# A change to a kernel

A Trainium2 kernel in raw Bass. Each change is traced through the code before it is run; then its result is given, and at the end why.

## The inputs

From the reference program:

~~~python
D_MODEL = 1024
BATCH = 1
SEQ = 512
DEPTH = 2
N_MIXERS = 2
N_MLA = (DEPTH + 1) // 2
N_HGRN = DEPTH // 2
MLA_HEADS = 8
MLA_Q_LORA = 512
MLA_KV_LORA = 256
MLA_NOPE = 128
MLA_ROPE = 64
MLA_V = 128
ROPE_BASE = 10000.0
ATTN_BLOCK = 128
HGRN_HEADS = 8
HGRN_DK = D_MODEL // HGRN_HEADS
HGRN_DV = D_MODEL // HGRN_HEADS
HGRN_CHUNK = 32
D_FF = 4 * D_MODEL
EPS = 1e-6
CHUNK = 64
Q_BLOCK = 128
A_HEADS = 8
A_LAT = 128
IDX_HEADS = 8
IDX_DIM = 64
TOPK_MAX = 256
A_Q_COLS = A_HEADS * A_LAT
A_IN_COLS = A_Q_COLS + A_LAT + IDX_HEADS * IDX_DIM + IDX_DIM + IDX_HEADS
B_HEADS = D_MODEL // 256
B_DK = D_MODEL // B_HEADS
B_DV = 2 * B_DK
B_IN_COLS = 2 * D_MODEL + 2 * (B_HEADS * B_DV)
D_FF_2 = 2816
CONV_W = 3
N_A = (DEPTH + N_MIXERS - 1) // N_MIXERS
N_B = DEPTH // N_MIXERS
_drawn_inputs = setup_inputs
def setup_inputs(seed=0):
    out = dict(first_inputs(seed))
    for name, value in second_inputs(seed + 1).items():
        if name != "x":
            out[name + "_2"] = value
    return out
def setup_inputs(seed=0):
    import zlib
    import numpy as np
    out = dict(_drawn_inputs(seed))
    spreads = {}
    factors = {'hgrn_lb_logits': 7.977,
     'norm_mix_g_2': 3.666,
     'norm_ffn_g_2': 5.184,
     'a_q_g_2': 8.0,
     'a_k_g_2': 8.0,
     'a_iq_g_2': 8.0,
     'a_ik_g_2': 8.0,
     'b_out_g_2': 8.0,
     'f_conv_b_2': 8.0}
    for name, (base, spread) in spreads.items():
        noise = np.random.default_rng([zlib.crc32(name.encode()), seed]).standard_normal(out[name].shape)
        drawn = base * np.exp(spread * noise) if base else spread * noise
        out[name] = __import__('jax').numpy.asarray(drawn.astype(out[name].dtype))
    for name, factor in factors.items():
        out[name] = (out[name] * factor).astype(out[name].dtype)
    return out
~~~

## The kernel

This version passes the check below. Parts that the changes do not touch are left out, as marked.

~~~python
from contextlib import ExitStack
import numpy as np
import concourse.bass as bass
from concourse import mybir
F32 = mybir.dt.float32
F32R = mybir.dt.float32r
I32 = mybir.dt.int32
ALU = mybir.AluOpType
ACT = mybir.ActivationFunctionType
P = 128
T = 512
TB = T // P
D = 1024
DC = D // P
RING = 4
# ... lines 16 to 22 left out
HG_HEADS, HG_CHUNK = 8, 32
HG_N = T // HG_CHUNK
HG_G = P // HG_CHUNK
DSA_HEADS, DSA_LAT, IDX_HEADS, IDX_DIM = 8, 128, 8, 64
# ... lines 27 to 67 left out
class Signal:
    def __init__(self, sem, per=1, credit=0):
        self.sem, self.per, self.credit = sem, per, credit
    def at(self, j, i=0):
        return self.sem, i * self.per + (j + 1 + self.credit)
class Slab:
    def __init__(self, kc, units, parts, across=False):
        self.kc, self.units, self.parts, self.across = kc, units, parts, across
        self.loads = len(parts(0))
class Stage:
    def __init__(self, before, turns, slabs):
        self.turns, self.slabs = turns, slabs
        self.per = sum(s.units for s in slabs)
        assert turns == 1 or (self.per % RING == 0 and len(slabs) % 2 == 0)
        self.base = before.end if before else 0
        self.end = self.base + turns * self.per
        self.slab_base = before.slab_end if before else 0
        self.slab_end = self.slab_base + turns * len(slabs)
        self.loads_base = before.loads_end if before else [0, 0]
        self.loads_per = [0, 0]
        self.first, at = [], 0
        self.loaded_at = []
        for q, s in enumerate(slabs):
            self.first.append(at)
            at += s.units
            self.loads_per[self.slot(q)] += s.loads
            self.loaded_at.append(self.loads_per[self.slot(q)])
        self.loads_end = [b + turns * n for b, n in zip(self.loads_base, self.loads_per)]
        self.before_last = before.slabs[-1].units if before else 0
# ... lines 97 to 112 left out
        last = min(self.before_last, self.slabs[-1].units) if self.turns > 1 else self.before_last
        return i * self.per + self.base - last
def turns(eng, n, body):
# ... lines 116 to 127 left out
def program(nc, x, positions, norm_gains, mla_w_in, mla_q_norm, mla_kv_norm, mla_w_uq, mla_w_ukv, mla_w_o, hgrn_w_in,
# ... lines 129 to 131 left out
    with ExitStack() as ctx:
# ... lines 133 to 136 left out
        def signal(name, per=1, credit=0):
            return Signal(sem(name), per, credit)
# ... lines 139 to 141 left out
        def shared(name, per=1, turns=1):
            s, used = shared_sems.get(name) or (sem(name), 0)
            shared_sems[name] = s, used + per * turns
            return Signal(s, per, used)
        def tile(t, c, width=T):
            return t[:, bass.ds(c * width, width)]
# ... lines 148 to 154 left out
        F = sb("F", 20 * T)
# ... lines 156 to 159 left out
        ident, ones, ones_half = tab["ident"], tab["ones"], tab["ones_half"]
        inv_freq, rope_sign, eps = (tab["small"][:, k:k + 1] for k in range(3))
# ... lines 162 to 170 left out
        iqk_gain = sb("iqk_gain", 1)
# ... lines 172 to 175 left out
        sq = [tile(F, 0), tile(F, 1)]
        log_ms, rstd = tile(F, 2), tile(F, 3)
        tmp = [tile(F, 4), tile(F, 5)]
        psum = [ctx.enter_context(nc.psum_tensor(f"proj{b}", [P, T], F32)) for b in range(RING)]
        aux = [ctx.enter_context(nc.psum_tensor(f"aux{b}", [P, T], F32)) for b in range(4)]
# ... lines 181 to 184 left out
        at = 0
# ... lines 186 to 199 left out
        for name, src in (("dsa_iq", a_iq_g_2), ("dsa_ik", a_ik_g_2)):
# ... lines 201 to 262 left out
        KEYS = (3, 4, 9, 10)
# ... lines 264 to 320 left out
        bank_free = [sem(f"bank_free{b}") for b in range(RING)]
        def raw_view(slot, s):
            if s.across:
                return raw[slot][:, 0:s.kc * T].rearrange("p (k n) -> p k n", k=s.kc)
# ... lines 325 to 327 left out
        FIRST_TABLES = ("small", "ident", "ones")
        FIRST_IN, TABLES_IN = 16 * (1 + len(FIRST_TABLES)), 16 * (len(TABLE_WIDTH) - len(FIRST_TABLES) + 1)
        stored = sem("stored")
        turned = signal("turned")
        x_turned, h_ready = signal("x_turned"), signal("h_ready")
        sq_ready, sq_used = signal("sq_ready"), signal("sq_used")
        log_ready, rstd_ready = signal("log_ready"), signal("rstd_ready")
        setup = signal("setup")
        lb_exp = signal("lb_exp")
        setup_lb_diff = (sem("lb_diff"), 1)
        def log_and_exp(act):
            act.preload_act_table_set("natural_log_exp_and_others")
        class Norm:
            squares = groups_done = 0
            def __init__(self, chunks, turns=1, groups=1, matrix=ones, size=None, bank=aux[0]):
                self.chunks, self.per, self.gper = chunks, chunks * groups, groups
                self.matrix, self.bank, self.size = matrix, bank, size or chunks * P
                self.base, self.gbase = Norm.squares, Norm.groups_done
                Norm.squares += turns * self.per
                Norm.groups_done += turns * groups
            def square(self, act, src, c, g=0, i=0):
                m, n = self.base + g * self.chunks + c, len(sq)
                before = m - n + 1 if c >= n else m - c
                if before > 0:
                    act.wait_ge(sq_used.sem, i * self.per + before)
                act.activation(sq[c % n], src, ACT.Square).then_inc(sq_ready.sem, 1)
            def sum(self, pe, c, g=0, i=0):
                m = self.base + g * self.chunks + c
                if c == 0 and self.gbase + g > 0:
                    pe.wait_ge(log_ready.sem, i * self.gper + self.gbase + g)
                pe.wait_ge(sq_ready.sem, i * self.per + m + 1)
                pe.matmul(self.bank[:], self.matrix[:], sq[c % len(sq)], start=c == 0,
                          stop=c == self.chunks - 1).then_inc(sq_used.sem, 1)
            def sum_tokens(self, pe, c, column, groups):
                m, n = self.base + c, groups.shape[1]
                if c == 0:
                    pe.wait_ge(log_ready.sem, self.gbase)
                pe.wait_ge(sq_ready.sem, m + 1)
                for t in range(0, T, 32):
                    k, there = column(t // P), slice(t % P, t % P + 32)
                    last = pe.matmul(self.bank[there, k:k + n], sq[c % 2][:, t:t + 32], groups, start=True, stop=True)
                last.then_inc(sq_used.sem, 1)
            def root(self, act, g=0, i=0, users=None, to=rstd):
                n = self.gbase + g
                if n > 0:
                    act.wait_ge(rstd_ready.sem, i * self.gper + n)
                act.wait_ge(sq_used.sem, i * self.per + self.base + (g + 1) * self.chunks)
                act.activation(log_ms, self.bank[:], ACT.Ln, bias=eps, scale=1.0 / self.size).then_inc(log_ready.sem, 1)
                act.wait_ge(log_ready.sem, i * self.gper + n + 1)
                if users is not None:
                    act.wait_ge(*users)
                act.activation(to, log_ms, ACT.Exp, scale=-0.5).then_inc(rstd_ready.sem, 1)
            def ready(self, g=0, i=0):
                return rstd_ready.sem, i * self.gper + self.gbase + g + 1
        class AddedNorm(Norm):
            def __init__(self, chunks, total, tiles=None, load=False):
                super().__init__(chunks)
                self.total, self.running, self.tiles, self.load = total, aux[1][:], tiles or sq, load
            def square(self, act, src, c):
                n = len(self.tiles)
                if c == 0 and self.tiles is sq and self.load:
                    log_and_exp(act)
                if self.base > 0 and c == 0:
                    act.wait_ge(sq_used.sem, self.base)
                if c > n:
                    act.wait_ge(sq_used.sem, self.base + c - n)
                act.activation(self.tiles[c % n] if c else self.running, src, ACT.Square).then_inc(sq_ready.sem, 1)
                if c == self.chunks - 1 and self.tiles is not sq and self.load:
                    log_and_exp(act)
            def add(self, dve, c):
                dve.wait_ge(sq_ready.sem, self.base + c + 1)
                if c >= 2:
                    dve.wait_ge(sq_used.sem, self.base + c - 1)
                dve.tensor_tensor(self.running if c < self.chunks - 1 else self.total, self.running,
                                  self.tiles[c % len(self.tiles)], ALU.add).then_inc(sq_used.sem, 1)
            def sum(self, pe):
                if self.gbase > 0:
                    pe.wait_ge(log_ready.sem, self.gbase)
                pe.wait_ge(sq_used.sem, self.base + self.chunks - 1)
                pe.matmul(self.bank[:], ones[:], self.total, start=True, stop=True).then_inc(sq_used.sem, 1)
        class LastDirect(AddedNorm):
            def add(self, dve, c):
                dve.wait_ge(sq_ready.sem, self.base + c + 1)
                if c >= 2:
                    dve.wait_ge(sq_used.sem, self.base + c - 1)
                dve.tensor_tensor(self.running if c < self.chunks - 2 else self.total, self.running,
                                  self.tiles[c % len(self.tiles)], ALU.add).then_inc(sq_used.sem, 1)
            def sum(self, pe):
                if self.gbase > 0:
                    pe.wait_ge(log_ready.sem, self.gbase)
                pe.wait_ge(sq_used.sem, self.base + self.chunks - 2)
                pe.matmul(self.bank[:], ones[:], self.total, start=True, stop=False).then_inc(sq_used.sem, 1)
                pe.wait_ge(sq_ready.sem, self.base + self.chunks)
                pe.matmul(self.bank[:], ones[:], self.tiles[(self.chunks - 1) % len(self.tiles)], start=False,
                          stop=True).then_inc(sq_used.sem, 1)
        class RoundedSum(Norm):
            def __init__(self, turns, size, total, high, low, one):
                super().__init__(RET_DV // P, turns=turns, size=size)
                self.total, self.running = total, aux[1][:]
                self.high, self.low, self.one = high, low, one
                self.high_ready, self.low_ready = shared("sum_high", 1, turns), shared("sum_low", 1, turns)
            def square(self, act, src, c, i):
                if c == 0:
                    act.wait_ge(sq_used.sem, i * self.per + self.base)
                if c == 3:
                    act.wait_ge(sq_used.sem, i * self.per + self.base + 1)
                act.activation(sq[c % 2] if c else self.running, src, ACT.Square).then_inc(sq_ready.sem, 1)
            def add(self, dve, c, i, final):
                dve.wait_ge(sq_ready.sem, i * self.per + self.base + c + 1)
                if c >= 2:
                    dve.wait_ge(sq_used.sem, i * self.per + self.base + c - 1)
                dve.tensor_tensor(self.total if c == final else self.running, self.running, sq[c % 2],
                                  ALU.add).then_inc(sq_used.sem, 1)
            def round(self, act, i):
                act.wait_ge(sq_used.sem, i * self.per + self.base + 3)
                act.copy(self.high, self.total).then_inc(self.high_ready.sem, 1)
            def rest(self, dve, i):
                dve.wait_ge(*self.high_ready.at(0, i))
                dve.tensor_tensor(self.low, self.total, self.high.bitcast(F32), ALU.subtract).then_inc(self.low_ready.sem, 1)
            def sum(self, pe, i):
                pe.wait_ge(log_ready.sem, i * self.gper + self.gbase)
                pe.wait_ge(*self.low_ready.at(0, i))
                pe.matmul(self.bank[:], self.one, self.high, start=True, stop=False)
                pe.matmul(self.bank[:], self.one, self.low, start=False, stop=True).then_inc(sq_used.sem, 1)
            def sum_at_once(self, pe, i):
                pe.wait_ge(log_ready.sem, i * self.gper + self.gbase)
                pe.wait_ge(sq_used.sem, i * self.per + self.base + 2)
                pe.matmul(self.bank[:], ones[:], self.total, start=True, stop=False).then_inc(sq_used.sem, 1)
                pe.wait_ge(sq_ready.sem, i * self.per + self.base + 4)
                pe.matmul(self.bank[:], ones[:], sq[1], start=False, stop=True).then_inc(sq_used.sem, 1)
        class Split:
            def __init__(self, per, turns=1, tiles=tmp):
                self.whole, self.high, self.low = (shared(f"split_{k}", per, turns) for k in ("whole", "hi", "lo"))
                self.tiles = tiles
# ... lines 462 to 486 left out
        def unit(pe, st, j, kc, hi, lo, i=0, k0=0, ready=None):
            open_unit(pe, st, j, i)
            for k in range(kc):
                if ready:
                    pe.wait_ge(*ready(k))
# ... lines 492 to 508 left out
        def unit_pair(pe, st, j, kc, hi, lo, i, ready):
            for u in (j, j + 1):
                open_unit(pe, st, u, i)
                for k in range(kc - 1):
                    if u == j:
                        pe.wait_ge(*ready(k))
                    unit_chunk(pe, st, u, k, kc, hi, lo)
            pe.wait_ge(*ready(kc - 1))
# ... lines 517 to 525 left out
        class LateNorm:
            def __init__(self, gain_name, gain_at, total, tiles=None, load=False):
                self.norm = AddedNorm(DC, total, tiles, load)
                self.high, self.low = shared("late_hi", DC), shared("late_lo", DC)
                self.gain = (gain_name, gain_at)
            def column(self, c):
                return gain(self.gain[0], self.gain[1] + c)
            def act(self, act, h_at, to=rstd):
                for c in range(DC):
                    act.wait_ge(*h_at(c))
                    act.activation(tile(a_hi, c), tile(hT, c), ACT.Identity, bias=zero,
                                   scale=self.column(c)).then_inc(self.high.sem, 1)
# ... lines 538 to 559 left out
        class PostNorm:
            def __init__(self, gain_at, total, load=False):
                self.norm = LastDirect(DC, total, load=load)
                self.scaled, self.added = shared("post_scaled", DC), shared("post_added", DC)
                self.gain_at = gain_at
                self.rstd, self.scaled_in = aux[0][:], aux[3][:]
            def root(self, act):
                self.norm.root(act, to=self.rstd)
            def dve(self, dve, then=None):
                dve.wait_ge(*self.norm.ready())
# ... lines 570 to 573 left out
                        dve.scalar_tensor_tensor(self.scaled_in, tile(acc, c), gain("norm", self.gain_at + c), self.rstd,
                                                 ALU.mult, ALU.mult).then_inc(self.scaled.sem, 1)
# ... lines 576 to 579 left out
        class Attention:
            def __init__(self, heads, turns, scale, pr, pt, following, row_scale=None, chained=False):
                self.heads, self.scale, self.pr, self.pt, self.row_scale = heads, scale, pr, pt, row_scale
                self.following, self.chained = following, chained
                self.n = n = heads * TB
                s = lambda k: shared(f"attn_{k}", n, turns)
                self.scores, self.masked, self.exped, self.inverted, self.normed, self.turned, self.turned_out = (
                    s(k) for k in ("scores", "masked", "exped", "inverted", "normed", "turned", "turned_out"))
                self.biased = s("biased") if row_scale else self.masked
                self.out = shared("attn_out", heads, turns)
                self.out_hi = shared("attn_out_hi", heads, turns)
                self.out_lo = shared("attn_out_lo", heads, turns)
# ... lines 592 to 621 left out
            def dve(self, dve, i, bias, out_lo, out_hi):
                for s in range(self.n + 6):
                    if s < self.n:
                        w, r = self.keys(s), slice(s % RING, s % RING + 1)
                        dve.wait_ge(*self.scores.at(s, i))
                        plain_wait(dve, s % RING)
# ... lines 628 to 646 left out
            def act(self, act, i, out_hi):
                for s in range(self.n + 5):
# ... lines 649 to 653 left out
                    if s < self.n:
                        w, r = self.keys(s), slice(s % RING, s % RING + 1)
                        act.wait_ge(*self.biased.at(s, i))
                        act.activation(self.pr[s % RING][:, 0:w], self.pr[s % RING][:, 0:w], ACT.Exp,
                                       bias=(row_bias if self.row_scale else row_min)[:, r],
                                       scale=self.row_scale(s)[1] if self.row_scale else -1.0,
# ... lines 660 to 670 left out
        pre_mla = LateNorm("norm", 0, tile(F, 12), sq + [tmp[0]] + [tile(F, 8 + k) for k in range(4)], load=True)
# ... lines 672 to 690 left out
        class Mlp:
            def __init__(self, l):
                self.l, self.st = l, st_mlp[l]
                self.pre = LateNorm("norm", 32 * l + 16, tile(F, 8), [tile(F, 10 + k) for k in range(DC - 1)])
                self.split = Split(DC, self.st.turns)
                self.factor, self.factor_ready = tile(F, 6), shared("mlp_factor_ready")
                self.post = PostNorm(32 * l + 24, tile(F, 9))
                self.relu = [aux[2][:], aux[3][:]]
                self.square = [aux[0][:], aux[1][:]]
            def pe(self, pe):
                def block(i, first):
# ... lines 702 to 707 left out
                    for m in range(DC):
                        unit(pe, self.st, DC + m, DC, g_hi, g_lo, i,
                             ready=(lambda k: self.split.low.at(k, i)) if m == 0 else None)
# ... lines 711 to 714 left out
            def act(self, act, h_at):
                self.pre.act(act, h_at)
                act.activation(self.factor, log_ms, ACT.Exp, scale=-1.0).then_inc(self.factor_ready.sem, 1)
                def block(i):
                    for j in range(DC):
                        emptied(act, self.st, j, i)
                        self.split.free(act, j, i)
                        act.activation(self.square[j % 2], self.relu[j % 2],
                                       ACT.Square).then_inc(self.split.whole.sem, 1)
                        act.wait_ge(*self.split.whole.at(j, i))
                        act.copy(tile(g_hi, j), self.square[j % 2]).then_inc(self.split.high.sem, 1)
# ... lines 726 to 761 left out
        class OutProj:
            def __init__(self, st, hi, lo, post):
                self.st, self.hi, self.lo, self.post = st, hi, lo, post
# ... lines 765 to 769 left out
            def pe(self, pe, ready, begun=0):
                if begun:
                    pe.wait_ge(*ready(DC - 1))
# ... lines 773 to 791 left out
        pre_hg = LateNorm("norm", 32, tile(F, 7), [tile(F, 10 + k) for k in range(DC - 1)])
# ... lines 793 to 797 left out
        hg_qdec = tile(F, 19)
        hg_qrel, hg_krel, hg_dec, hg_kdec = hg_e
        hg_state, hg_v, hg_kT, hg_a, hg_gate = tile(acc, 0, 4 * T), tile(acc, 4), tile(acc, 5), tile(acc, 6), tile(acc, 7)
        hg_f_ready, hg_k_ready, hg_logf_ready, hg_b_ready, hg_d_ready, hg_d2_ready = (
            signal(f"hg_{n}_ready") for n in ("f", "k", "logf", "b", "d", "d2"))
        hg_e_ready = signal("hg_e_ready", 4)
        hg_q_ready, hg_sig_ready, hg_gate_ready = (signal(f"hg_{n}_ready") for n in ("q", "sig", "gate"))
        hg_rel_ready, hg_dec_ready = signal("hg_rel_ready", 2), signal("hg_dec_ready", 2)
        hg_cleared = signal("hg_cleared")
        hg_scores, hg_masked = signal("hg_scores"), signal("hg_masked")
        hg_v_turned, hg_v_ready, hg_k_turned, hg_kT_ready = (
            signal(f"hg_{n}") for n in ("v_turned", "v_ready", "k_turned", "kT_ready"))
        hg_u, hg_state_ready = signal("hg_u"), signal("hg_state_ready", HG_N - 1)
        hg_o = signal("hg_o")
        hg_squares, hg_log, hg_rstd = r_square, r_log, r_col
        hg_ytok = tmp[1]
        hg_summed, hg_logged, hg_rooted, hg_scaled, hg_y_turned = (
            signal(f"hg_{n}") for n in ("summed", "logged", "rooted", "scaled", "y_turned"))
        first_halves, half_high = signal("first_halves"), signal("half_high")
        s_hg = Split(1, HG_HEADS)
        post_hg = PostNorm(40, tile(F, 7))
        out_hg = OutProj(st_hg_o, g_hi, g_lo, post_hg)
        mlp.append(Mlp(1))
        pre_dsa = LateNorm("mix", 0, tile(F, 14), [tile(F, 6 + k) for k in range(DC - 1)])
        dsa_factor = tile(F, 15)
        idx_q, idx_k = [tile(F, 6 + c) for c in range(4)], tile(F, 10)
        dsa_cT, dsa_kT, dsa_c = tile(F, 11), tile(F, 12), tile(F, 13)
        dsa_bias = [None, tmp[0], tile(F, 16), tile(F, 17)]
        idx_rel = [tile(F, 18), tile(F, 19), tile(acc, 6), tile(acc, 7)]
        wiT = tile(F, 16)
# ... lines 828 to 834 stand in the diff
        c_turned, c_ready = signal("c_turned"), signal("c_ready")
        wi_ready, wi_scaled = signal("wi_ready"), signal("wi_scaled")
        r_sums, r_ready, r_factors = (signal(n) for n in ("r_sums", "r_ready", "r_factors"))
        rel_ready, rel_taken, rel_scaled, rel_first, rel_added = (
            signal(n) for n in ("rel_ready", "rel_taken", "rel_scaled", "rel_first", "rel_added"))
        dsa_bias_ready = signal("dsa_bias_ready")
        DSA_TURN = 4
        DSA_COLS = DSA_TURN * TB
        n_dq = Norm(DSA_TURN, groups=DSA_HEADS // DSA_TURN, size=DSA_LAT, bank=aux[2])
        q_ln_ready, q_rough_ready = (signal(f"q_{n}_ready", DSA_HEADS // DSA_TURN) for n in ("ln", "rough"))
        q_step = signal("q_step", 5)
        at_dsa = [Attention(DSA_TURN, 1, DSA_SCALE, [tile(F, k) for k in (10, 11, 18, 19)], sq, [st_dsa_o.bank(0)],
# ... lines 847 to 849 left out
        REL = [(b, h) for b in range(1, TB) for h in range(IDX_HEADS)]
        Q0 = 6
        REL_SPLIT = {9: 2, 11: 3}
        class Ffn:
            def __init__(self, l):
                self.l = l
                self.pre = LateNorm("ffn", DC * l, tile(F, 14), load=l == 1)
                self.u = [[tile(F, 6 + 2 * s + r) for r in range(2)] for s in range(2)]
                self.x = [[aux[2 * s + r][:] for r in range(2)] for s in range(2)]
                self.parts = []
                for k, (st, first, size) in enumerate(st_ffn[l]):
                    self.parts.append((st, first, size, Split(size, st.turns), shared("ffn_tap2", 2 * size, st.turns),
                                       shared("ffn_tap1", 2 * size, st.turns), shared("ffn_tap0", 2 * size, st.turns),
                                       shared("ffn_silu", size, st.turns)))
                self.last = st_ffn[l][-1]
            def h_at(self, c):
                st, _, size = self.last
# ... lines 867 to 881 left out
            def act(self, act, h_at):
                self.pre.act(act, h_at)
                l = self.l
                for st, first, size, split, tap2, tap1, tap0, silu in self.parts:
                    def block(i):
                        for j in range(size):
                            for s in range(2):
# ... lines 889 to 891 left out
                                act.activation(u, self.x[s][j % 2], ACT.Identity, bias=conv_col(l, 3, c),
                                               scale=conv_col(l, 2, c)).then_inc(tap2.sem, 1)
# ... lines 894 to 899 left out
            def dve(self, dve, then=None):
                dve.wait_ge(*self.pre.norm.ready())
                l = self.l
                for st, first, size, split, tap2, tap1, tap0, silu in self.parts:
                    def block(i):
# ... lines 905 to 908 left out
                        for j in range(size):
                            for s in range(2):
                                u, x, n = self.u[s][j % 2], self.x[s][j % 2], 2 * j + s
                                bank = arrived(dve, st, n, i)
                                dve.tensor_tensor(x, bank[:], rstd, ALU.mult).then_inc(*taken(st, n))
                                if s == 0 and j >= 1:
                                    rest(j - 1)
                                for k in (1, 0):
                                    back = 2 - k
                                    dve.wait_ge(*(tap2 if k else tap1).at(n, i))
                                    dve.scalar_tensor_tensor(
                                        u[:, back:T], x[:, 0:T - back], conv_col(l, k, i * DC + first + j + s * FF2C),
                                        u[:, back:T], ALU.mult, ALU.add).then_inc((tap1 if k else tap0).sem, 1)
# ... lines 922 to 926 left out
                        for m in range(DC):
                            bank = arrived(dve, st, 2 * size + m, i)
                            dve.tensor_tensor(tile(hT, m), bank[:], tile(hT, m),
                                              ALU.add).then_inc(*taken(st, 2 * size + m))
# ... lines 931 to 963 left out
        def _(sp):
# ... lines 965 to 967 left out
            def row_parts():
                for dst, src in row_loads:
                    sp.dma_start(dst, src).then_inc(rows_in, 16)
# ... lines 971 to 976 left out
            for st in stages:
                def load(i):
                    for q, s in enumerate(st.slabs):
# ... lines 980 to 986 left out
                        for c, n, src in s.parts(i):
                            sp.dma_start(v[:, :, c:c + n], src).then_inc(loaded[st.slot(q)], 16)
# ... lines 989 to 994 left out
        def _(pool):
            pool.wait_ge(first_in, FIRST_IN)
            def rel_sums(b):
                w = (b + 1) * P
                for h in range(IDX_HEADS):
                    r = (b - 1) * IDX_HEADS + h
                    pool.wait_ge(*rel_scaled.at(r - IDX_HEADS))
                    if h:
                        pool.wait_ge(*rel_added.at(r - IDX_HEADS - 1))
# ... lines 1004 to 1006 left out
            def key_scaled():
                pool.wait_ge(*key_gained.at(0))
                pool.wait_ge(*n_key.ready())
                pool.tensor_tensor(dsa_kT, dsa_kT, rstd, ALU.mult).then_inc(key_ready.sem, 1)
# ... lines 1011 to 1030 left out
            for st in stages:
                def split(i):
                    for q, s in enumerate(st.slabs):
                        pool.wait_ge(loaded[st.slot(q)], st.loaded(q, i))
                        v = raw_view(st.slot(q), s)
                        for m in range(s.units):
# ... lines 1037 to 1041 left out
                            elif st.base + j >= RING:
                                pool.wait_ge(unit_done, st.done(j - RING, i))
                            pool.tensor_tensor(pool_carrier[:], zero, zero, ALU.add)
                            kc = DC if s.across else s.kc
                            if s.across:
                                src = raw[st.slot(q)][:, m * DC * P:(m + 1) * DC * P].rearrange("p (k n) -> p k n", k=DC)
                            else:
                                src = v[:, :, m * P:m * P + P]
# ... lines 1050 to 1054 left out
                            if halves_apart:
# ... lines 1056 to 1058 left out
                                pool.wait_ge(unit_done, st.done(j - RING, i))
                            pool.tensor_scalar(hi[:, n:], src[:, n:], 1.0, 0.0, ALU.mult, ALU.add).then_inc(hi_split, 1)
# ... lines 1061 to 1075 left out
        def _(act):
# ... lines 1077 to 1080 left out
            def sine(k, dst, src):
                act.wait_ge(*angle_ready.at(k))
                act.activation(dst, src, ACT.Sin).then_inc(sin_ready.sem, 1)
# ... lines 1084 to 1095 left out
            act.activation(lb[:, DC:3 * DC], lb[:, DC:3 * DC], ACT.Exp).then_inc(lb_exp.sem, 1)
# ... lines 1097 to 1128 left out
            def hg_gates(i):
# ... lines 1130 to 1132 left out
                act.activation(hg_logf, hg_f, ACT.Ln).then_inc(hg_logf_ready.sem, 1)
                log_and_exp(act)
                act.wait_ge(*hg_d_ready.at(0, i))
                act.activation(hg_e[0], hg_d, ACT.Exp).then_inc(hg_e_ready.sem, 1)
                act.activation(hg_e[1], hg_d, ACT.Exp, scale=-1.0).then_inc(hg_e_ready.sem, 1)
                act.activation(hg_e[2], hg_b, ACT.Exp).then_inc(hg_e_ready.sem, 1)
                act.wait_ge(*hg_d2_ready.at(0, i))
                act.activation(hg_e[3], hg_d2, ACT.Exp).then_inc(hg_e_ready.sem, 1)
# ... lines 1141 to 1145 left out
            def hg_normed(i):
# ... lines 1147 to 1152 left out
                act.activation(hg_log[:], hg_squares[:], ACT.Ln, bias=eps, scale=1.0 / P).then_inc(hg_logged.sem, 1)
                act.wait_ge(*hg_logged.at(0, i))
                act.activation(hg_rstd[:], hg_log[:], ACT.Exp, scale=-0.5).then_inc(hg_rooted.sem, 1)
# ... lines 1156 to 1177 left out
            pre_dsa.act(act, mlp[1].post.added.at, dsa_factor)
            by_head = lambda t, h0, h1: t.rearrange("p (b h) -> p b h", b=TB)[:, :, h0:h1]
            def iq_root(n, h0, h1):
                act.wait_ge(sq_used.sem, n.base + n.chunks)
                act.activation(by_head(iq_log[:], h0, h1), by_head(iq_cols, h0, h1), ACT.Ln, bias=eps,
                               scale=1.0 / IDX_DIM).then_inc(log_ready.sem, 1)
                act.wait_ge(log_ready.sem, n.gbase + 1)
                act.activation(by_head(iq_rstd[:], h0, h1), by_head(iq_log[:], h0, h1), ACT.Exp,
                               scale=-0.5).then_inc(rstd_ready.sem, 1)
            def rel_relu(r):
                w = (REL[r][0] + 1) * P
                if r >= IDX_HEADS + 4:
                    act.wait_ge(*rel_added.at(r - IDX_HEADS - 4))
                elif r >= 4:
                    act.wait_ge(*rel_first.at(r - 4))
                act.wait_ge(*rel_ready.at(r))
                act.activation(idx_rel[r % 4][:, 0:w], aux[r % 2][:, 0:w], ACT.Relu).then_inc(rel_taken.sem, 1)
            def rel_scale(r):
                b, h = REL[r]
                w, c = (b + 1) * P, b * IDX_HEADS + h
                if r == IDX_HEADS:
                    act.wait_ge(*wi_scaled.at(0))
                act.wait_ge(*rel_taken.at(r))
                act.activation(idx_rel[r % 4][:, 0:w], idx_rel[r % 4][:, 0:w], ACT.Identity, bias=zero,
                               scale=wi_tok[:, c:c + 1]).then_inc(rel_scaled.sem, 1)
            for g in range(3):
                emptied(act, st_dsa, IQ_UNIT[g])
                n_iq.square(act, idx_q[g], g)
                if g == 1:
# ... lines 1207 to 1220 stand in the diff
            act.activation(r_col[:], r_log[:], ACT.Exp, scale=-0.5).then_inc(r_ready.sem, 1)
            act.wait_ge(*r_ready.at(2))
            act.activation(r_square[:], r_square[:], ACT.Identity, bias=zero, scale=1.0 / DSA_LAT).then_inc(r_factors.sem, 1)
            act.activation(r_col[:], r_col[:], ACT.Identity, bias=zero, scale=0.5).then_inc(r_factors.sem, 1)
            emptied(act, st_dsa, C_UNIT)
            n_key.square(act, dsa_cT, 0)
            act.activation(dsa_kT, dsa_cT, ACT.Identity, bias=zero, scale=qk_gain[:]).then_inc(key_gained.sem, 1)
            act_block = lambda t, g, b: t[:, g * DSA_COLS:(g + 1) * DSA_COLS].rearrange("p (c b) -> p c b", b=TB)[:, :, b:b + 1]
            def q_root(g):
                s = slice(g * DSA_COLS, (g + 1) * DSA_COLS)
                act.wait_ge(sq_used.sem, n_dq.base + (g + 1) * DSA_TURN)
                act.wait_ge(*r_factors.at(0))
                for b in range(TB):
                    last = act.activation(act_block(q_ms[:], g, b), act_block(aux[2], g, b), ACT.Identity, bias=eps,
                                          scale=r_square[:, b:b + 1])
                last.then_inc(log_ready.sem, 1)
                act.wait_ge(log_ready.sem, n_dq.gbase + g + 1)
                act.activation(q_log[:, s], q_ms[:, s], ACT.Ln).then_inc(q_ln_ready.sem, 1)
                act.wait_ge(*q_ln_ready.at(g))
                act.activation(q_rough[:, s], q_log[:, s], ACT.Exp, scale=-0.5).then_inc(q_rough_ready.sem, 1)
            def q_take(q):
                bank = arrived(act, st_dsa, Q0 + q)
                n_dq.square(act, bank[:], q % DSA_TURN, q // DSA_TURN)
                if q == 6:
                    act.wait_ge(*rel_added.at(len(REL) - IDX_HEADS - 1))
                act.copy(tile(acc, q), bank[:]).then_inc(*taken(st_dsa, Q0 + q))
            for h in range(IDX_HEADS):
                rel_relu(IDX_HEADS + h)
                rel_scale(IDX_HEADS + h)
# ... lines 1250 to 1271 left out
            def ret_head(st, i, h, last):
                early = 2 if last else RV
                for b in range(ret_wide):
                    act.wait_ge(*ret_v_done.at(b, h))
                    act.activation(ret_v_hi[b], psum[st.bank(b)][:], ACT.Identity, bias=zero,
                                   scale=ret_cols[:, b:b + 1]).then_inc(ret_v_high.sem, 1)
# ... lines 1278 to 1306 left out
        def _(dve):
# ... lines 1308 to 1337 left out
            dve.wait_ge(*pre_mla.norm.ready())
# ... lines 1339 to 1364 left out
            def normed_c(n, gain_name, first, count_c):
                dve.wait_ge(*n.ready())
# ... lines 1367 to 1409 left out
            dve.wait_ge(*pre_hg.norm.ready())
# ... lines 1411 to 1480 left out
            mlp[1].dve(dve, pre_dsa)
            pre_dsa.adds(dve)
            dve.wait_ge(*pre_dsa.norm.ready())
            def dsa_take(g, dst):
                bank = arrived(dve, st_dsa, g)
                dve.tensor_tensor(dst, bank[:], dsa_factor, ALU.mult).then_inc(*taken(st_dsa, g))
            for g in range(3):
                dsa_take(IQ_UNIT[g], idx_q[g])
            bank = arrived(dve, st_dsa, IK_UNIT)
            for r in range(2):
                there = slice(r * IDX_DIM, (r + 1) * IDX_DIM)
# ... lines 1492 to 1500 stand in the diff
            dve.wait_ge(*wi_scaled.at(0))
            for h in range(IDX_HEADS):
                dve.wait_ge(*rel_taken.at(h))
                if h:
                    dve.wait_ge(*rel_first.at(h - 1))
                c = IDX_HEADS + h
                dve.scalar_tensor_tensor(dsa_bias[1][:, 0:2 * P], idx_rel[h % 4][:, 0:2 * P], wi_tok[:, c:c + 1],
                                         dsa_bias[1][:, 0:2 * P] if h else causal("admissible", 1), ALU.mult,
                                         ALU.add).then_inc(rel_first.sem, 1)
                if h == 5:
                    dsa_take(C_UNIT, dsa_cT)
            for b in range(1, TB):
                w = (b + 1) * P
                score = dsa_bias[b][:, 0:w]
                dve.wait_ge(*(rel_added.at((b - 1) * IDX_HEADS - 1) if b > 1 else rel_first.at(IDX_HEADS - 1)))
# ... lines 1516 to 1523 left out
            for g in range(DSA_HEADS // DSA_TURN):
                dve.wait_ge(*n_dq.ready(g))
# ... lines 1526 to 1535 left out
            dve.wait_ge(*pre_ret.norm.ready())
            for table in (ret_cos, ret_sin):
                dve.tensor_tensor(table[:], table[:], rstd, ALU.mult).then_inc(ret_factors.sem, 1)
            dve.tensor_copy(ret_factor[:], rstd).then_inc(ret_factors.sem, 1)
# ... lines 1540 to 1557 left out
            def ret_head(st, i, h, last):
# ... lines 1559 to 1600 left out
                dve.wait_ge(*n_ret.ready(0, h))
# ... lines 1602 to 1650 left out
            for k in range(2 * TB):
                dve.wait_ge(*out_turned.at(k))
                dve.tensor_copy(acc[:, k * T:k * T + T], aux[k % 4][:]).then_inc(out_ready.sem, 1)
        @block.tensor
        def _(pe):
# ... lines 1656 to 1681 left out
            def mla_heads(st, i):
# ... lines 1683 to 1693 left out
                for j in range(st.per):
# ... lines 1695 to 1702 left out
                    else:
                        unit(pe, st, j, MLA_KV // P, g_hi, g_lo, k0=MLA_Q // P,
                             ready=(lambda k: s_c.low.at(4 + k)) if j == KEYS[0] else None)
# ... lines 1706 to 1749 left out
            def hg_output(i):
# ... lines 1751 to 1754 left out
                for n in range(1, HG_N):
                    g, c = n // HG_G, n % HG_G
                    there = slice(c * HG_CHUNK, (c + 1) * HG_CHUNK)
# ... lines 1758 to 1808 left out
            hg_outer(HG_HEADS - 1)
            unit_chunk(pe, st_hg_o, 1, HG_HEADS - 2, DC, g_hi, g_lo)
            out_hg.early(pe, (2,))
            hg_output(HG_HEADS - 1)
            open_unit(pe, st_hg_o, 3, 0)
            for k in range(DC - 1):
                if k == DC - 3:
                    hg_turn(HG_HEADS - 1)
                unit_chunk(pe, st_hg_o, 3, k, DC, g_hi, g_lo)
            out_hg.pe(pe, hg_ready, 4)
# ... lines 1819 to 1826 stand in the diff
                    pe.wait_ge(log_ready.sem, n_dq.gbase + 1)
                n_dq.sum_tokens(pe, c, lambda b: c * TB + b, ones[:, 0:1])
            def rel_pair(r):
                b, h = REL[r]
                w = (b + 1) * P
                if r >= 2:
                    pe.wait_ge(*rel_taken.at(r - 1))
                for k in range(2):
                    rows = slice(k * IDX_DIM, (k + 1) * IDX_DIM)
                    pe.matmul(aux[k][:, 0:w], idx_q[h // 2][rows, b * P:b * P + P], idx_k[rows, 0:w],
# ... lines 1837 to 1843 stand in the diff
                        pe.transpose(wi_cols[:, b * IDX_HEADS:(b + 1) * IDX_HEADS],
# ... lines 1845 to 1863 stand in the diff
                unit_chunk(pe, st_dsa, Q0, k, DC, a_hi, a_lo)
                if k % 2:
                    rel_pair(IDX_HEADS + k - 1)
                if k == 4:
                    emptied(pe, st_dsa, C_UNIT)
                    turn_block(pe, aux[2], dsa_cT).then_inc(c_turned.sem, 1)
            open_unit(pe, st_dsa, Q0 + 1, 0)
            for k in range(DC):
                if k == 2:
                    pe.wait_ge(*c_ready.at(0))
                    n_key.sum(pe, 0)
                unit_chunk(pe, st_dsa, Q0 + 1, k, DC, a_hi, a_lo)
            q_sums(0)
            for q in (2, 3):
                open_unit(pe, st_dsa, Q0 + q, 0)
                for k in range(DC):
                    unit_chunk(pe, st_dsa, Q0 + q, k, DC, a_hi, a_lo)
                    if k % 4 == 3:
                        rel_pair(2 * IDX_HEADS + (q - 2) * (DC // 2) + k // 2 - 1)
# ... lines 1883 to 1888 left out
            def dsa_score(g, t, o, w):
                if g == 0 and t == 2:
                    for q in range(DSA_HEADS - RING, DSA_HEADS):
# ... lines 1892 to 1905 left out
            for j in (2, 3):
                unit(pe, st_ret_qk, j, DC, a_hi, a_lo)
                if j == 2:
                    pe.wait_ge(*pre_ret.norm.ready())
# ... lines 1910 to 1971 left out
            def ret_out(st, j, i, h, paired=False):
                if paired:
                    unit_pair(pe, st, j, RV, g_hi, g_lo, i, lambda k: s_ret.low.at(k, h))
                for m in range(2 if paired else 0, DC):
                    unit(pe, st, j + m, RV, g_hi, g_lo, i,
                         ready=(lambda k: s_ret.low.at(k, h)) if m == 0 else None)
# ... lines 1978 to 2020 left out
~~~

## The check

Each version is built for the chip and then run in the instruction-level simulator with its race detector on. The run must end, and the outputs must be finite and agree with the reference within bounds. A version can fail by a data race, a semaphore race, a deadlock, NaN or inf, wrong values, a read of memory that it has not written, or a refusal by the build. The simulator fills memory that was never written with NaN and refuses most reads of bytes that still belong to an earlier tile.

## Change 1, to the kernel above

~~~diff
--- before.py
+++ after.py
@@ -828,7 +828,8 @@
         IQ_UNIT, IK_UNIT, C_UNIT = (0, 1, 2, 4), 3, 5
         r_cols, wi_cols, iq_cols = (aux[3][:, k:k + n] for k, n in ((0, TB), (32, TB * IDX_HEADS), (64, TB * IDX_HEADS)))
         n_iq = Norm(3, size=IDX_DIM, bank=aux[3])
-        n_ik = Norm(1, matrix=ones_half, size=IDX_DIM)
+        ik_square, ik_log = tile(F, 14), log_ms
+        ik_squared, ik_summed, ik_logged, ik_ready = (signal(f"ik_{n}") for n in ("squared", "summed", "logged", "ready"))
         n_iq_last = Norm(1, size=IDX_DIM, bank=aux[3])
         n_key = Norm(1, bank=aux[2])
         idx_ready, key_gained, key_ready = signal("idx_ready"), signal("key_gained"), signal("key_ready")
@@ -1207,14 +1208,19 @@
                     act.wait_ge(*r_sums.at(0))
                     act.activation(r_log[:], r_cols, ACT.Ln, bias=eps, scale=1.0 / D).then_inc(r_ready.sem, 1)
             emptied(act, st_dsa, IK_UNIT)
-            n_ik.square(act, idx_k, 0)
+            act.activation(ik_square, idx_k, ACT.Square).then_inc(ik_squared.sem, 1)
+            act.wait_ge(*ik_summed.at(0))
+            act.activation(ik_log, aux[0][:], ACT.Ln, bias=eps, scale=1.0 / IDX_DIM).then_inc(ik_logged.sem, 1)
+            act.wait_ge(*ik_logged.at(0))
+            act.activation(rstd, ik_log, ACT.Exp, scale=-0.5).then_inc(ik_ready.sem, 1)
             iq_root(n_iq, 0, 6)
             act.copy(wi_tok[:], wi_cols).then_inc(wi_ready.sem, 1)
-            n_ik.root(act)
+            for r in range(RING):
+                rel_relu(r)
             emptied(act, st_dsa, IQ_UNIT[3])
             n_iq_last.square(act, idx_q[3], 0)
             iq_root(n_iq_last, 6, 8)
-            for r in range(IDX_HEADS):
+            for r in range(RING, IDX_HEADS):
                 rel_relu(r)
             act.wait_ge(*r_ready.at(0))
             act.activation(r_square[:], r_log[:], ACT.Exp, scale=-1.0).then_inc(r_ready.sem, 1)
@@ -1492,9 +1498,9 @@
                 dve.tensor_tensor(idx_k[there, :], bank[0:IDX_DIM, :], dsa_factor[there, :], ALU.mult)
             dve.scalar_tensor_tensor(wiT[0:IDX_HEADS, :], bank[IDX_DIM:IDX_KW, :], IDX_SCALE, dsa_factor[0:IDX_HEADS, :],
                                      ALU.mult, ALU.mult).then_inc(*taken(st_dsa, IK_UNIT))
+            dve.wait_ge(*ik_ready.at(0))
+            dve.scalar_tensor_tensor(idx_k, idx_k, iqk_gain[:], rstd, ALU.mult, ALU.mult).then_inc(idx_ready.sem, 1)
             dsa_take(IQ_UNIT[3], idx_q[3])
-            dve.wait_ge(*n_ik.ready())
-            dve.scalar_tensor_tensor(idx_k, idx_k, iqk_gain[:], rstd, ALU.mult, ALU.mult).then_inc(idx_ready.sem, 1)
             dve.wait_ge(*wi_ready.at(0))
             dve.wait_ge(*n_iq_last.ready())
             dve.tensor_tensor(wi_tok[:], wi_tok[:], iq_rstd[:], ALU.mult).then_inc(wi_scaled.sem, 1)
@@ -1819,8 +1825,9 @@
             mlp[1].pe(pe)
             units_together(pe, st_dsa, range(3), pre_dsa, 0)
             pre_dsa.sum_in_unit(pe, st_dsa, IK_UNIT, a_hi, a_lo)
-            for b in range(TB):
-                last = pe.matmul(r_cols[:, b:b + 1], pre_dsa.norm.total[:, b * P:b * P + P], ones[:, 0:1], start=True, stop=True)
+            for t in range(0, T, 32):
+                there = slice(t % P, t % P + 32)
+                last = pe.matmul(r_cols[there, t // P:t // P + 1], pre_dsa.norm.total[:, t:t + 32], ones[:, 0:1], start=True, stop=True)
             last.then_inc(r_sums.sem, 1)
             def q_sums(c):
                 if c == DSA_TURN:
@@ -1837,7 +1844,10 @@
                               start=True, stop=True).then_inc(rel_ready.sem, 1)
             open_unit(pe, st_dsa, IQ_UNIT[3], 0)
             for k in range(DC):
-                if k == 2:
+                if k == 4:
+                    pe.wait_ge(*ik_squared.at(0))
+                    pe.matmul(aux[0][:], ones_half[:], ik_square, start=True, stop=True).then_inc(ik_summed.sem, 1)
+                if k == 5:
                     pe.wait_ge(*r_ready.at(0))
                     emptied(pe, st_dsa, IK_UNIT)
                     for b in range(TB):
@@ -1845,19 +1855,21 @@
                                      wiT[0:IDX_HEADS, b * P:b * P + P], ident[0:IDX_HEADS, 0:IDX_HEADS])
                     for c in range(3):
                         n_iq.sum_tokens(pe, c, lambda b, c=c: 64 + b * IDX_HEADS + 2 * c, halves)
-                if k == 5:
-                    n_ik.sum(pe, 0)
                 unit_chunk(pe, st_dsa, IQ_UNIT[3], k, DC, a_hi, a_lo)
             open_unit(pe, st_dsa, C_UNIT, 0)
             for k in range(DC):
+                if k == 0:
+                    pe.wait_ge(*idx_ready.at(0))
+                    rel_pair(0)
+                if k == 2:
+                    rel_pair(2)
                 unit_chunk(pe, st_dsa, C_UNIT, k, DC, a_hi, a_lo)
                 if k == 2:
                     emptied(pe, st_dsa, IQ_UNIT[3])
                     pe.wait_ge(*wi_ready.at(0))
                     n_iq_last.sum_tokens(pe, 0, lambda b: 64 + b * IDX_HEADS + 6, halves)
-                    pe.wait_ge(*idx_ready.at(0))
-                if k >= 3 and k % 2:
-                    rel_pair(k - 3)
+                if k == 5:
+                    rel_pair(4)
             rel_pair(6)
             open_unit(pe, st_dsa, Q0, 0)
             for k in range(DC):
~~~

### Trace

1. The diff, hunk by hunk.
   - Definitions: `n_ik` is dropped. `ik_square` = F tile 14, `ik_log` = `log_ms`, and four new signals `ik_squared`, `ik_summed`, `ik_logged`, `ik_ready` appear.
   - Scalar queue: the square, Ln and Exp for `idx_k` are issued by hand. `rel_relu(0..3)` moves ahead of `n_iq_last`; `rel_relu(4..7)` stays after it.
   - Vector queue: the `idx_k` scaling moves ahead of `dsa_take(IQ_UNIT[3], ...)` and waits on `ik_ready`.
   - Tensor queue: the `r_cols` sums go in 32-token pieces into `aux[3]`.
   - Tensor queue, unit `IQ_UNIT[3]`: an `ik` matmul into `aux[0]` at k == 4; the block with the `wi` transposes and the `n_iq` token sums moves from k == 2 to k == 5; `n_ik.sum` goes.
   - Tensor queue, `C_UNIT`: `rel_pair(0)` at k 0, `rel_pair(2)` at k 2, `rel_pair(4)` after k 5; `rel_pair(6)` unchanged.

2. Counts after `n_ik` is removed. The norms are built as `n_iq`, `n_iq_last`, `n_key`, and later `n_dq`. Let `n_iq.base` = B. Then `n_iq` owns squares B..B+2, `n_iq_last` owns B+3 and `n_key` B+4. The removed block took one `sq_ready`, one `sq_used`, one `log_ready` and one `rstd_ready` increment along with one square and one group, so the running totals still match issue order.

3. F tile 14 as `ik_square`. It is `pre_dsa`'s `total`, read by the tensor engine in `pre_dsa.norm.total[:, t:t + 32]`. Could the new Square overwrite it too early? The scalar queue passes `act.wait_ge(*r_sums.at(0))` at g == 1, before the Square, and `last.then_inc(r_sums.sem, 1)` sits on the last of those 16 matmuls. The Trainium skill's page on TensorE states that matmuls complete in program order, so the overwrite is ordered.

4. `r_cols` pieces. t = 0 writes partitions 0-31, column 0; t = 160 writes partitions 32-63, column 1; t = 480 writes partitions 96-127, column 3. `there` is `t % P`, the column is `t // P`; all 128 × 4 elements are written. Each has start and stop, nothing accumulates, and starts are at 0/32/64/96, the legal column tiles. This closes.

5. `log_ms`, `rstd`, `aux[0]`. Ln reads `aux[0]` after `ik_summed`, Exp after `ik_logged`, and the vector scaling after `ik_ready`. The earlier Ln of `pre_dsa` on `aux[0]` precedes the scalar Square whose `ik_squared` the matmul awaits. These chains are ordered, provided they run at all.

6. Do they run? Follow the scalar queue before the new Square:
   `for g in range(3): emptied(act, st_dsa, IQ_UNIT[g]); n_iq.square(act, idx_q[g], g)`.
   In `square`, n = `len(sq)` = 2, as `sq = [tile(F, 0), tile(F, 1)]`.
   - c = 0: m = B, `before = m - c` = B. It waits until all earlier sums are used.
   - c = 1: m = B+1, `before = m - c` = B. No new requirement.
   - c = 2: m = B+2, `before = m - n + 1` = B+1. So `act.wait_ge(sq_used.sem, B+1)`.
   The third square reuses `sq[0]` and therefore needs the first `n_iq` token sum finished. At g == 1 the queue also waits on `r_sums` and issues the `r_log` Ln, incrementing `r_ready`; neither is blocked.

7. Who raises `sq_used` to B+1? The increment comes from `n_iq.sum_tokens(pe, 0, ...)`: `last.then_inc(sq_used.sem, 1)`. In the new order it stands in the tensor queue under `if k == 5:` of the `IQ_UNIT[3]` loop.
   In the same loop, earlier, stands:
   `if k == 4: pe.wait_ge(*ik_squared.at(0))`.
   `ik_squared` has one producer: `act.activation(ik_square, idx_k, ACT.Square).then_inc(ik_squared.sem, 1)`. It comes after `emptied(act, st_dsa, IK_UNIT)`, which comes after the whole `for g in range(3)` loop.

8. Run the two queues by hand.
   - Scalar: squares g = 0 and g = 1 are issued (`sq_ready` B+1, B+2), then `r_log`; g = 2 stops at `sq_used` ≥ B+1 with the count at B.
   - Tensor: `units_together`, `sum_in_unit`, the `r_cols` sums, `open_unit(IQ_UNIT[3])`, chunks k = 0..3, then k = 4 stops at `ik_squared` ≥ 1 with the count at 0.
   - The scalar engine needs the k == 5 block; the tensor engine needs the Square after g = 2. Neither can advance.
   Before the change the `n_iq` sums were at k == 2 and `n_ik.sum` at k == 5, so c = 0 was summed before anything waited on the `idx_k` square.

9. Can `sq_used` already stand at B+1 by other means? B is the total of squares claimed by all norms built earlier. An `AddedNorm` of eight chunks gives seven adds and one matmul, eight in all; `LastDirect` gives six adds and two matmuls, also eight. The only later holders are `n_iq_last` and `n_key`, whose squares come later on the same scalar queue. The vector queue cannot help: it raises `sq_used` only in `add`, and `pre_dsa.adds(dve)` is already behind it. The body of `pre_dsa.sum_in_unit` is left out, but its increments belong to `pre_dsa`'s own share. The cycle stays closed.

10. The remaining places, briefly. The vector queue waits on `ik_ready` before `dsa_take(IQ_UNIT[3], idx_q[3])`, so it blocks behind the same cycle. Were the cycle absent, `rel_pair(2)` needs `rel_taken.at(1)` from `rel_relu(1)`, issued before `n_iq_last`, and `rel_relu(4)` needs `rel_first.at(0)`, which follows `wi_scaled` and `n_iq_last`; both are reachable. `rel_pair(6)` needs `idx_q[3]`, covered by `emptied(pe, st_dsa, IQ_UNIT[3])` at k == 2. Four semaphores are added; the total cannot be formed from the printed lines.

11. Weighing. The wait cycle between the scalar queue (`sq_used` ≥ B+1 for `n_iq.square` at g = 2) and the tensor queue (`ik_squared` at k == 4) does not depend on timing, since both queues issue their waits in program order on every schedule. No earlier race or bad access was found. The forecast is a hang in the indexer part, with the vector engine and the later stages waiting behind it.

Verdict before the run: it deadlocks (chance of passing: 3 in 100).

### Result

The version deadlocked.

~~~text
DeadlockException: Deadlock detected!
simulate(): machine quiescent with 39 timeline(s) still parked — deadlock:
  core 0 I-12768: parked on SemWait { wait: SyncWait { sync_type: semaphore, id: 180, ant_name: Some("ik_squared"), wait_mode: sem_ge_imm, wait_value: Some(1), wait_reg: None }, receive_overhead_ns: 29 }
  core 0 I-1598: parked on SemWait { wait: SyncWait { sync_type: semaphore, id: 104, ant_name: Some("unit_done"), wait_mode: sem_ge_imm, wait_value: Some(210), wait_reg: None }, receive_overhead_ns: 35 }
[cut]
~~~

## Trying a fix

Steps 6 to 8 found this cycle: the parked `ik_squared` wait for 1 is the tensor queue's at k == 4. The `unit_done` wait for 210 belongs to another queue, likely downstream; the rest is cut. With the two-tile ring and the scalar queue's order kept, the first `n_iq` sum must precede that wait, so only the moved block's position changes.

~~~diff
--- before.py
+++ after.py
@@ -1848,5 +1848,5 @@
                     pe.wait_ge(*ik_squared.at(0))
                     pe.matmul(aux[0][:], ones_half[:], ik_square, start=True, stop=True).then_inc(ik_summed.sem, 1)
-                if k == 5:
+                if k == 2:
                     pe.wait_ge(*r_ready.at(0))
                     emptied(pe, st_dsa, IK_UNIT)
~~~

At k == 2 the block waits for `r_ready`, issued at g == 1, and its first sum raises `sq_used` to B+1. The third square and then the `ik` Square can follow before k == 4 needs `ik_squared`. The early `rel_pair` calls and by-hand `idx_k` chain stay. No count or space changes. The remaining risk is a race on `rstd`, `log_ms` or F tile 14 that the hang hid; the printed waits order these. Chance of passing: 88 in 100.

The patched version passed the check.

The pass confirms that the cycle was the only fault the check meets; the patched version was not run on a chip. The patch cures the fault: the `n_iq` sums again precede the wait for `ik_squared`. It gives up one part of the change, the block's move to k == 5 behind the `ik` matmul. The early `rel_pair` calls and the `ik` matmul at k == 4 stay. Placing the `ik` matmul and its wait behind the moved block at k == 5 would break this cycle too; that was not run.

## Why change 1 failed

A cycle of waits that in-order queues issue in program order hangs on every schedule; the rule comes from the code. Before change 1 the token sums stood at k == 2, ahead of the `n_ik` sum at k == 5, which protected these lines. A chip would hang as well: the Trainium skill's hang-debugging page names an unsatisfiable set of semaphore waits as a cause.

The trace in hindsight. Steps 6 to 8 decided it: the wait of the third square, the place of the token sum, and both queues run by hand to the stop.

Step 9 is false in "The only later holders are `n_iq_last` and `n_key`": `n_dq`, two groups of four squares, also raises `sq_used`, as do later norms. Their squares come later on the same scalar queue, so the cycle stands.

Step 9 also rested on the left-out body of `sum_in_unit`, and on left-out lines for the claim that the vector queue raises `sq_used` "only in `add`". The semaphore total that step 10 left open is settled by the pass: the patched version keeps all four new signals.

To carry over. When a wait is added to a queue ahead of work that used to come earlier, check whether its producer sits behind a wait for that moved work, buffer-reuse waits such as a two-tile ring's third use included.
